# A change to a kernel

A Trainium2 kernel in Tile. Each change is traced through the code before it is run; then its result is given, and at the end why.

## The inputs

From the reference program:

~~~python
D_MODEL = 1024
BATCH = 1
SEQ = 512
DEPTH = 2
CHUNK = 64
N_META = 16
Q_BLOCK = 128
PAD = Q_BLOCK - N_META
N_A_LAYERS = DEPTH // 2
N_B_LAYERS = DEPTH - N_A_LAYERS
RMS_EPS = 1e-6
GN_EPS = 1e-5
ROPE_THETA = 10000.0
MASK_VALUE = -1e30
RET_HEADS = 4
RET_QK_DIM = D_MODEL // RET_HEADS
RET_V_DIM = 2 * D_MODEL // RET_HEADS
RET_IN = 2 * RET_HEADS * RET_QK_DIM + 2 * RET_HEADS * RET_V_DIM
MLA_HEADS = 8
MLA_NOPE = 128
MLA_ROPE = 64
MLA_V = 128
MLA_Q_RANK = 768
MLA_KV_RANK = 512
FFN_HIDDEN = ((8 * D_MODEL + 3 * 256 - 1) // (3 * 256)) * 256
kernel_name = "yoco_retention_mla_meta_chunk_causal_trunk"
_drawn_inputs = setup_inputs
def setup_inputs(seed: int = 0) -> dict:
    key = jax.random.key(seed)
    ks = jax.random.split(key, 24)
    f32 = jnp.float32
    res = (2 * DEPTH) ** -0.5
    def w(k, shape, fan_in, scale=1.0):
        return jax.random.normal(k, shape, f32) * (fan_in ** -0.5) * scale
    def gain(k, shape):
        return 1.0 + 0.02 * jax.random.normal(k, shape, f32)
    return {
        "x": jax.random.normal(ks[0], (BATCH, SEQ, D_MODEL), f32),
        "meta": jax.random.normal(ks[1], (N_META, D_MODEL), f32),
        "norm_mix_g": gain(ks[2], (DEPTH, D_MODEL)),
        "norm_ffn_g": gain(ks[3], (DEPTH, D_MODEL)),
        "ret_w_in": w(ks[4], (N_A_LAYERS, D_MODEL, RET_IN), D_MODEL),
        "ret_gn_g": gain(ks[5], (N_A_LAYERS, RET_HEADS * RET_V_DIM)),
        "ret_w_o": w(ks[6], (N_A_LAYERS, RET_HEADS * RET_V_DIM, D_MODEL), RET_HEADS * RET_V_DIM, res),
        "mla_norm_kv_g": gain(ks[7], (D_MODEL,)),
        "mla_w_kv_a": w(ks[8], (D_MODEL, MLA_KV_RANK + MLA_ROPE), D_MODEL),
        "mla_kv_a_norm_g": gain(ks[9], (MLA_KV_RANK,)),
        "mla_w_kv_b": w(ks[10], (MLA_KV_RANK, MLA_HEADS * (MLA_NOPE + MLA_V)), MLA_KV_RANK),
        "mla_w_q_a": w(ks[11], (N_B_LAYERS, D_MODEL, MLA_Q_RANK), D_MODEL),
        "mla_q_a_norm_g": gain(ks[12], (N_B_LAYERS, MLA_Q_RANK)),
        "mla_w_q_b": w(ks[13], (N_B_LAYERS, MLA_Q_RANK, MLA_HEADS * (MLA_NOPE + MLA_ROPE)), MLA_Q_RANK),
        "mla_w_o": w(ks[14], (N_B_LAYERS, MLA_HEADS * MLA_V, D_MODEL), MLA_HEADS * MLA_V, res),
        "ffn_w1": w(ks[15], (DEPTH, D_MODEL, FFN_HIDDEN), D_MODEL),
        "ffn_w3": w(ks[16], (DEPTH, D_MODEL, FFN_HIDDEN), D_MODEL),
        "ffn_w2": w(ks[17], (DEPTH, FFN_HIDDEN, D_MODEL), FFN_HIDDEN, res),
        "final_g": gain(ks[18], (D_MODEL,)),
    }
def setup_inputs(seed=0):
    import zlib
    import numpy as np
    out = dict(_drawn_inputs(seed))
    spreads = {}
    factors = {'norm_mix_g': 4.311,
     'norm_ffn_g': 5.255,
     'ret_gn_g': 8.0,
     'mla_norm_kv_g': 8.0,
     'mla_kv_a_norm_g': 8.0,
     'mla_q_a_norm_g': 8.0,
     'final_g': 2.907}
    for name, (base, spread) in spreads.items():
        noise = np.random.default_rng([zlib.crc32(name.encode()), seed]).standard_normal(out[name].shape)
        drawn = base * np.exp(spread * noise) if base else spread * noise
        out[name] = __import__('jax').numpy.asarray(drawn.astype(out[name].dtype))
    for name, factor in factors.items():
        out[name] = (out[name] * factor).astype(out[name].dtype)
    return out
~~~

## The kernel

This version passes the check below. Parts that the changes do not touch are left out, as marked.

~~~python
# ... lines 1 to 4 stand in the diff
import concourse.tile as tile
from concourse import mybir
from concourse.bass_utils import run_bass_kernel_spmd
F32 = mybir.dt.float32
F32R = mybir.dt.float32r
BF16 = mybir.dt.bfloat16
AF = mybir.ActivationFunctionType
ALU = mybir.AluOpType
AX = mybir.AxisListType
PSUM = bass.MemoryType.PSUM
P = 128
D = 1024
KD = D // P
SEQ = 512
META = 16
T = SEQ + META
HT = T // 2
CHUNK = 64
RH = 4
RDV = 512
MH = 8
NOPE = 128
ROPE = 64
QRANK = 768
KVRANK = 512
HID = 2816
KH = HID // P
XOFF = 144
TW = XOFF + SEQ
RMS_EPS = 1e-6
GN_EPS = 1e-5
MASK = -1e30
WC = 1024
SLOTS = 61
# ... lines 39 to 44 stand in the diff
        nc = self.nc
        self.cp = ctx.enter_context(tc.tile_pool(name="const", bufs=1))
        self.wp = ctx.enter_context(tc.tile_pool(name="wts", bufs=3))
        self.sp = ctx.enter_context(tc.tile_pool(name="acts", bufs=SLOTS))
        self.tp = ctx.enter_context(tc.tile_pool(name="temps", bufs=4))
        self.small = ctx.enter_context(tc.tile_pool(name="small", bufs=6))
        self.pp = ctx.enter_context(tc.tile_pool(name="psum", bufs=4, space=PSUM))
        self.n = 0
    def name(self, s):
        self.n += 1
        return f"{s}_{self.n}"
    def slot(self, dtype=F32):
        return self.sp.tile([P, T], dtype, tag="slot", name=self.name("s"))
    def temp(self):
        return self.tp.tile([P, T], F32, tag="tmp", name=self.name("t"))
    def ps(self):
        return self.pp.tile([P, 1024], F32, tag="ps", name=self.name("ps"))
    def const(self, shape, dtype=F32, name=None, src=None, eng=None):
        t = self.cp.tile(shape, dtype, tag=name, name=name)
        if src is not None:
            (eng or self.nc.gpsimd).dma_start(out=t, in_=src)
        return t
    @staticmethod
    def halves(ps):
        return ps.rearrange("p (h c) -> p h c", h=2)[:, :, :HT]
    @staticmethod
    def two(x):
        return x.rearrange("p (h c) -> p h c", h=2)
    def view(self, ps, full):
        return self.halves(ps) if full else ps[:, :SEQ]
    def cols(self, x, full):
        return self.two(x[:, :T]) if full else x[:, :SEQ]
    def tt(self, out, a, b, op):
        self.nc.vector.tensor_tensor(out=out, in0=a, in1=b, op=op)
    def split(self, hi, lo, src):
        self.nc.scalar.copy(out=hi, in_=src)
        self.tt(lo, src, hi.bitcast(F32), ALU.subtract)
    def split_scaled(self, hi, lo, src, scale):
# ... lines 83 to 94 stand in the diff
        for i, (p, q) in enumerate(((0, 0), (0, 1), (1, 0))):
            s, e = first and i == 0, last and i == 2
            if full:
                for h in range(2):
# ... lines 99 to 115 stand in the diff
    def square_add(self, acc, x, first):
        if first:
            self.nc.scalar.activation(out=acc, in_=x, func=AF.Square)
        else:
            t = self.temp()
            tv = t[:, : acc.shape[-1]]
            self.nc.scalar.activation(out=tv, in_=x, func=AF.Square)
            self.tt(acc, acc, tv, ALU.add)
    def colsum(self, acc, full):
        ps = self.ps()
        if full:
            for h in range(2):
                self.nc.tensor.matmul(ps[:, h * 512 : h * 512 + HT], self.ones, acc[:, h * HT : (h + 1) * HT],
                                      start=True, stop=True)
        else:
            self.nc.tensor.matmul(ps[:, :SEQ], self.ones, acc[:, :SEQ], start=True, stop=True)
        return ps
    def rstd(self, r, acc, n, eps, full):
        ps = self.colsum(acc, full)
        rv = self.cols(r, full)
        self.nc.scalar.activation(out=rv, in_=self.view(ps, full), func=AF.Sqrt, scale=1.0 / n, bias=eps)
        w = T if full else SEQ
        self.nc.vector.reciprocal(out=r[:, :w], in_=r[:, :w])
    def g(self, name, i):
        o = GAINS[name][0] + i
        return self.gains[:, o : o + 1]
    def run(self):
# ... lines 143 to 150 stand in the diff
        nc.vector.memset(self.eps_rms, RMS_EPS)
# ... lines 152 to 160 stand in the diff
        n = T if full else SEQ
        hi, lo = self.slot(F32R), self.slot(F32R)
        self.split_scaled(hi[:, :n], lo[:, :n], v, self.g(name, k))
# ... lines 164 to 176 stand in the diff
        pc = self.ps()
        for j in range(5):
            lo, n = (16 + P * j, P) if j < 4 else (0, META)
            nc.tensor.matmul(pc[:n, j : j + 1], acc[:, lo : lo + n], self.ones[:, 0:1], start=True, stop=True)
        nc.vector.memset(rc, 1.0)
        for lo, hi, n in ((0, 4, P), (4, 5, META)):
            nc.vector.tensor_scalar(out=rc[:n, lo:hi], in0=pc[:n, lo:hi], scalar1=1.0 / D, scalar2=RMS_EPS,
                                    op0=ALU.mult, op1=ALU.add)
        nc.vector.reciprocal(out=rc, in_=rc)
# ... lines 186 to 198 stand in the diff
            def silu_gate(m, ps):
                t = self.temp()
                self.tt(self.two(t), self.halves(ps), self.two(r), ALU.mult)
# ... lines 202 to 214 stand in the diff
            m1, m2 = self.temp(), self.temp()
            self.tt(self.two(m1), u, self.two(cu), ALU.mult)
            self.tt(self.two(m2), w, self.two(cw), ALU.mult)
            self.tt(m1, m1, m2, op)
            hi, lo = self.slot(F32R), self.slot(F32R)
            self.split(hi, lo, m1)
            out.append((hi, lo))
        return out
    def ret_values(self, hd, x):
        v = [(self.slot(F32R), self.slot(F32R)) for _ in range(5)]
        for c in range(2):
            src = self.a["w_v"][2 * hd + c]
            w = [self.weights(src[:, i * WC : (i + 1) * WC]) for i in range(2)]
            for j in range(5):
                t0, n = (META + P * j, P) if j < 4 else (0, META)
                ps = self.ps()
                for k in range(KD):
                    hi, lo = (u[:, (k % 4) * 256 : (k % 4 + 1) * 256] for u in w[k // 4])
                    for i, (p, q) in enumerate(((0, hi), (0, lo), (1, hi))):
                        self.nc.tensor.matmul(ps[:n, :256], x[k][p][:, t0 : t0 + n], q,
                                              start=k == 0 and i == 0, stop=k == KD - 1 and i == 2)
                cs = slice(c * 256, (c + 1) * 256)
                self.split(v[j][0][:n, cs], v[j][1][:n, cs], ps[:n, :256])
        return v
    def ret_scores(self, q, k, dec, decm, rc):
        nc = self.nc
        out = []
        for j in range(5):
# ... lines 243 to 252 left out
            c0 = hs[0] * HT
# ... lines 254 to 257 left out
            if len(hs) == 2:
                pv, tv, dv = self.halves(ps)[:n], self.two(t)[:n], self.two(table)
            else:
                pv, tv, dv = ps[:n, 512 : 512 + HT], t[:n, :w], table
# ... lines 262 to 266 left out
            else:
                hi, lo = self.slot(F32R), self.slot(F32R)
                off = 0
            self.split(hi[:n, off : off + w], lo[:n, off : off + w], t[:n, :w])
            out.append((hi, lo, off, hs, n))
        return out
    def ret_out(self, sc, v):
        o = []
        for vt in range(4):
            ps = self.ps()
            for half in range(2):
                js = [j for j in range(5) if half in sc[j][3]]
                for j in js:
                    hi, lo, off, hs, n = sc[j]
                    c0 = off + (half * HT if len(hs) == 2 else 0)
                    for i, (p, s) in enumerate(((0, hi), (0, lo), (1, hi))):
                        self.nc.tensor.matmul(ps[:, half * 512 : half * 512 + HT],
                                              v[j][p][:n, vt * P : (vt + 1) * P], s[:n, c0 : c0 + HT],
                                              start=j == js[0] and i == 0, stop=j == js[-1] and i == 2)
            t = self.slot()
# ... lines 287 to 307 stand in the diff
            self.tt(o[vt], o[vt], gate[vt], ALU.mult)
# ... lines 309 to 315 stand in the diff
            for i in range(2):
                m = 2 * mp + i
                ps = self.ps()
                for k in range(4):
                    c = slice((i * 4 + k) * P, (i * 4 + k + 1) * P)
# ... lines 321 to 333 stand in the diff
        def evac(m, ps):
            got.append(ps)
            if m % 2 == 0:
                return
            p1, p3 = got
            got.clear()
            t, u = self.temp(), self.temp()
            self.tt(self.cols(t, full), self.view(p1, full), rv, ALU.mult)
            self.tt(self.cols(u, full), self.view(p3, full), rv, ALU.mult)
            nc.scalar.activation(out=t[:, :n], in_=t[:, :n], func=AF.Silu)
            self.tt(u[:, :n], u[:, :n], t[:, :n], ALU.mult)
            hi, lo = self.slot(F32R), self.slot(F32R)
            self.split(hi[:, :n], lo[:, :n], u[:, :n])
            hid.append((hi, lo))
# ... lines 348 to 389 stand in the diff
        self.ident = self.const([P, P], name="ident", src=a["ident"])
        self.ma = self.const([P, P], BF16, name="ma")
        nc.vector.memset(self.ma, 0.0)
        nc.vector.memset(self.ma[0:1, 0:CHUNK], 1.0)
# ... lines 394 to 410 stand in the diff
                for k in range(4):
# ... lines 412 to 435 stand in the diff
        for k, z in enumerate(raw):
            self.nc.vector.scalar_tensor_tensor(out=z[:, :w], in0=z[:, :w], scalar=self.g(name, k), in1=r[:, :w],
                                                op0=ALU.mult, op1=ALU.mult)
            hi, lo = self.slot(F32R), self.slot(F32R)
# ... lines 440 to 449 stand in the diff
            for k in range(4):
                hi, lo = (u[:, k * 256 : (k + 1) * 256] for u in w)
# ... lines 452 to 466 stand in the diff
        for half, (cu, cw, op) in enumerate(((c, s, ALU.subtract), (s, c, ALU.add))):
            m1, m2 = self.temp()[:, :SEQ], self.temp()[:, :SEQ]
            self.tt(m1, p1, cu, ALU.mult)
            self.tt(m2, p2, cw, ALU.mult)
            self.tt(m1, m1, m2, op)
            hi, lo = self.slot(F32R), self.slot(F32R)
            self.split(hi[:, :SEQ], lo[:, :SEQ], m1)
# ... lines 474 to 541 stand in the diff
                                                in1=r[:, :SEQ], op0=ALU.mult, op1=ALU.mult)
            self.nc.sync.dma_start(out=self.a["outT"][:, k], in_=t[:, :SEQ])
def _blocks(w, cols=P):
    k, m = w.shape
    return np.ascontiguousarray(
        w.reshape(k // P, P, m // cols, cols).transpose(2, 1, 0, 3)).reshape(m // cols, P, k // P * cols)
def _angles(dim):
    inv = np.float32(1.0) / (np.float32(10000.0) ** (np.arange(0, dim, 2, dtype=np.float32) / np.float32(dim)))
    ang = np.arange(T, dtype=np.float32)[None, :] * inv.astype(np.float32)[:, None]
    return np.cos(ang).astype(np.float32), np.sin(ang).astype(np.float32)
def _constants():
    c, s = _angles(256)
    trig = np.stack([c, s], 1)
    c, s = _angles(ROPE)
    ktrig = np.concatenate([c, c, -s, s], 0)
    qtrig = np.stack([np.tile(c[:, META:], (4, 1)), np.tile(s[:, META:], (4, 1))], 1)
    gamma = 1.0 - 2.0 ** (-5.0 - np.arange(RH))
    m = np.arange(P)[:, None]
    x = np.arange(-XOFF, SEQ)[None, :]
    seen = x // CHUNK >= m // CHUNK
    decay = np.where(seen[None], gamma[:, None, None] ** np.abs(x - m)[None], 0.0) / 16.0
    t = np.arange(T)[None, :]
    mm = np.arange(META)[:, None]
# ... lines 565 to 568 left out
def _arrays(i):
# ... lines 570 to 573 left out
    gains = [i["norm_mix_g"][0], i["norm_ffn_g"][0], i["mla_norm_kv_g"], i["norm_mix_g"][1], i["norm_ffn_g"][1],
             i["final_g"], i["mla_kv_a_norm_g"], i["mla_q_a_norm_g"][0], i["ret_gn_g"][0]]
    a["gains"] = np.ascontiguousarray(np.concatenate(gains).reshape(NG, P).T)
    w = i["ret_w_in"][0]
    a["w_q"], a["w_k"], a["w_g"] = _blocks(w[:, :D]), _blocks(w[:, D : 2 * D]), _blocks(w[:, 4 * D :])
    a["w_v"] = _blocks(w[:, 2 * D : 4 * D], 256)
    wo = i["ret_w_o"][0].reshape(RH, 4, P, 4, 2, P)
    a["w_ro"] = np.ascontiguousarray(wo.transpose(0, 3, 2, 4, 1, 5)).reshape(RH, 4, P, WC)
    for n in range(2):
        w1, w3 = _blocks(i["ffn_w1"][n]), _blocks(i["ffn_w3"][n])
        a[f"w13_{n}"] = np.ascontiguousarray(np.stack([w1, w3], 1)).reshape(2 * KH, P, D)
        a[f"w2_{n}"] = np.stack([_blocks(z) for z in np.split(i["ffn_w2"][n], 2)])
    wk = i["mla_w_kv_a"]
    r1, r2 = wk[:, KVRANK : KVRANK + 32], wk[:, KVRANK + 32 :]
    a["w_kva"] = _blocks(np.concatenate([wk[:, :KVRANK], r1, r2, r2, r1], 1))
    kb = i["mla_w_kv_b"].reshape(KVRANK, MH, 2, NOPE)
    kk = kb[:, :, 0].reshape(4, P, 4, 2, NOPE).transpose(2, 1, 3, 0, 4)
    a["w_kbk"] = np.ascontiguousarray(kk).reshape(4, P, WC)
    a["w_kbv"] = _blocks(np.ascontiguousarray(kb[:, :, 1]).reshape(KVRANK, MH * NOPE), 256)
    a["w_qa"] = _blocks(i["mla_w_q_a"][0])
    qb = i["mla_w_q_b"][0].reshape(QRANK, MH, NOPE + ROPE)
# ... lines 595 to 601 stand in the diff
    nc = bacc.Bacc("TRN2", target_bir_lowering=False, num_devices=1)
    a = {k: nc.dram_tensor(k, v.shape, mybir.dt.from_np(v.dtype), kind="ExternalInput").ap()
         for k, v in arrays.items()}
    a["outT"] = nc.dram_tensor("outT", (P, KD, SEQ), F32, kind="ExternalOutput").ap()
    with tile.TileContext(nc) as tc:
        with ExitStack() as ctx:
            Kernel(ctx, tc, a).run()
    r = run_bass_kernel_spmd(nc, [arrays], core_ids=[0])
    out = np.asarray(r.results[0]["outT"]).transpose(1, 0, 2).reshape(D, SEQ)
    return np.ascontiguousarray(out.T)[None]
~~~

## The check

Each version is built for the chip and then run in the instruction-level simulator with its race detector on. The run must end, and the outputs must be finite and agree with the reference within bounds. A version can fail by a data race, a semaphore race, a deadlock, NaN or inf, wrong values, a read of memory that it has not written, or a refusal by the build. The simulator fills memory that was never written with NaN and refuses most reads of bytes that still belong to an earlier tile. Tile gives a tile its slot at its first write; tiles of one tag take their slots in the order in which the code first writes them, while other ready work may be reordered; a deadlock over slots is found when the kernel is built.

## Change 1, to the kernel above

~~~diff
--- before.py
+++ after.py
@@ -1,4 +1,5 @@
 from contextlib import ExitStack
+from functools import partial
 import numpy as np
 import concourse.bacc as bacc
 import concourse.bass as bass
@@ -39,6 +40,90 @@
 GAINS = {"mix0": (0, 8), "ffn0": (8, 8), "kv": (16, 8), "mix1": (24, 8), "ffn1": (32, 8),
          "final": (40, 8), "kva": (48, 4), "qa": (52, 6), "gn": (58, 16)}
 NG = 74
+def drain(steps):
+    for _ in steps:
+        pass
+class Filler:
+    def __init__(self, work):
+        self.work = work
+    def step(self):
+        while self.work:
+            first = next(iter(self.work))
+            try:
+                return next(self.work[first])
+            except StopIteration:
+                del self.work[first]
+    def until(self, name):
+        while name in self.work:
+            first = next(iter(self.work))
+            drain(self.work.pop(first))
+class Head:
+    def __init__(self, k, kn, v, vi, qn, qr, krh, krl):
+        self.k, self.nc = k, k.nc
+        self.kn, self.v, self.vi, self.qn, self.qr, self.krh, self.krl = kn, v, vi, qn, qr, krh, krl
+        self.p = [None] * 4
+    def scores(self, i):
+        nc = self.nc
+        scale = (NOPE + ROPE) ** -0.5
+        kn, qn = self.kn, self.qn
+        qs = slice(i * P, (i + 1) * P)
+        nk = META + P * (i + 1)
+        ps = self.k.ps()
+        spans = [(0, max(nk, 256))] if nk <= 512 else [(0, HT), (HT, HT)]
+        for b, (c0, w) in enumerate(spans):
+            out = ps[:, b * 512 : b * 512 + w]
+            cs = slice(c0, c0 + w)
+            terms = [(qn[0], kn[0]), (qn[0], kn[1]), (qn[1], kn[0]), (self.qr, self.krh), (self.qr, self.krl)]
+            m0 = nk - CHUNK - c0
+            masked = 0 <= m0 < w
+            for t, (x, y) in enumerate(terms):
+                nc.tensor.matmul(out, x[:, qs], y[:, cs], start=t == 0, stop=t == 4 and not masked)
+            if masked:
+                nc.tensor.matmul(ps[:, b * 512 + m0 : b * 512 + m0 + CHUNK], self.k.ma, self.k.mb,
+                                 start=False, stop=True)
+        one = len(spans) == 1
+        sv = ps[:, :nk] if one else self.k.halves(ps)
+        p = self.p[i] = self.k.temp()
+        pv = p[:, :nk] if one else self.k.two(p)
+        mx = self.k.small.tile([P, 4], F32, tag="mx", name=self.k.name("mx"))
+        nc.vector.tensor_reduce(out=mx[:, 0:1], in_=sv, op=ALU.max, axis=AX.X if one else AX.XY)
+        nc.vector.tensor_scalar(out=mx[:, 1:2], in0=mx[:, 0:1], scalar1=-scale, scalar2=None, op0=ALU.mult)
+        nc.scalar.activation(out=pv, in_=sv, func=AF.Exp, scale=scale, bias=mx[:, 1:2], accum_out=mx[:, 2:3])
+        nc.vector.reciprocal(out=mx[:, 3:4], in_=mx[:, 2:3])
+        nc.vector.tensor_scalar(out=p[:, :nk], in0=p[:, :nk], scalar1=mx[:, 3:4], scalar2=None, op0=ALU.mult)
+    def weights(self, i):
+        k, nc, p = self.k, self.nc, self.p[i]
+        qs = slice(i * P, (i + 1) * P)
+        if i == 0:
+            self.ph = k.tp.tile([P, 4, SEQ], F32R, tag="pth", name=k.name("pth"), bufs=1)
+            self.pl = k.tp.tile([P, 4, SEQ], F32R, tag="ptl", name=k.name("ptl"), bufs=1)
+            self.mh, self.ml = (z[:META, 2:4, 0:256] for z in (self.ph, self.pl))
+            for z in (self.ph, self.pl):
+                nc.vector.memset(z.bitcast(F32)[:, 3, 256:384], 0.0)
+        pt = k.ps()
+        for j in range(i + 1):
+            nc.tensor.transpose(pt[:, j * P : (j + 1) * P], p[:, META + j * P : META + (j + 1) * P], k.ident)
+        nc.tensor.transpose(pt[:META, 512 : 512 + P], p[:, :META], k.ident)
+        ptv = pt[:, : (i + 1) * P].rearrange("p (j q) -> p j q", q=P)
+        k.split(self.ph[:, : i + 1, qs], self.pl[:, : i + 1, qs], ptv)
+        qm = slice(i % 2 * P, i % 2 * P + P)
+        k.split(self.mh[:, i // 2, qm], self.ml[:, i // 2, qm], pt[:META, 512 : 512 + P])
+    def values(self):
+        k, nc = self.k, self.nc
+        po = k.ps()
+        for j in range(5):
+            vh, vl = (u[:, self.vi * P : (self.vi + 1) * P] for u in self.v[j])
+            if j < 4:
+                q0 = min(j, 2) * P
+                parts = [(po[:, q0:SEQ], self.ph[:, j, q0:], self.pl[:, j, q0:])]
+            else:
+                parts = [(po[:, c * 256 : (c + 1) * 256], self.mh[:, c], self.ml[:, c]) for c in range(2)]
+            for out, ph, pl in parts:
+                for t, (x, y) in enumerate(((vh, ph), (vh, pl), (vl, ph))):
+                    nc.tensor.matmul(out, x, y, start=j == 0 and t == 0, stop=j == 4 and t == 2)
+        hi, lo = k.slot(F32R), k.slot(F32R)
+        k.split(hi[:, :SEQ], lo[:, :SEQ], po[:, :SEQ])
+        return hi, lo
 class Kernel:
     def __init__(self, ctx, tc, a):
         self.tc, self.nc, self.a = tc, tc.nc, a
@@ -83,12 +168,14 @@
         self.nc.scalar.activation(out=hi, in_=src, func=AF.Copy, scale=scale)
         self.nc.vector.scalar_tensor_tensor(
             out=lo, in0=src, scalar=scale, in1=hi.bitcast(F32), op0=ALU.mult, op1=ALU.subtract)
-    def weights(self, src, n=WC):
+    def weights(self, src, n=WC, pieces=1):
         raw = self.wp.tile([P, WC], F32, tag="raw", name=self.name("raw"))
-        self.nc.sync.dma_start(out=raw[:, :n], in_=src)
         hi = self.wp.tile([P, WC], F32R, tag="whi", name=self.name("whi"))
         lo = self.wp.tile([P, WC], F32R, tag="wlo", name=self.name("wlo"))
-        self.split(hi[:, :n], lo[:, :n], raw[:, :n])
+        for i in range(pieces):
+            c = slice(i * n // pieces, (i + 1) * n // pieces)
+            self.nc.sync.dma_start(out=raw[:, c], in_=src[:, c])
+            self.split(hi[:, c], lo[:, c], raw[:, c])
         return hi, lo
     def mm(self, ps, w, x, first, last, full):
         mm = self.nc.tensor.matmul
@@ -99,17 +186,24 @@
                     mm(ps[:, h * 512 : h * 512 + HT], w[p], x[q][:, h * HT : (h + 1) * HT], start=s, stop=e)
             else:
                 mm(ps[:, :SEQ], w[p], x[q], start=s, stop=e)
-    def gemm(self, src, m0, nm, x, full, chunk_k=8, evac=None, sizes=None):
+    def gemm(self, src, m0, nm, x, full, chunk_k=8, evac=None, abreast=1, pieces=1):
         nk = len(x)
-        for m in range(m0, m0 + nm):
-            ps = self.ps()
+        m = m0
+        while m < m0 + nm:
+            ms = range(m, m + (abreast if m == m0 else 1))
+            ps = [self.ps() for _ in ms]
             for k0 in range(0, nk, chunk_k):
                 k1 = min(nk, k0 + chunk_k)
-                hi, lo = self.weights(src[m][:, k0 * P : k1 * P], (k1 - k0) * P)
+                ws = [self.weights(src[i][:, k0 * P : k1 * P], (k1 - k0) * P, pieces) for i in ms]
                 for k in range(k0, k1):
                     c = slice((k - k0) * P, (k - k0 + 1) * P)
-                    self.mm(ps, (hi[:, c], lo[:, c]), self.pair(x[k], full), k == 0, k == nk - 1, full)
-            evac(m, ps)
+                    xk = self.pair(x[k]() if callable(x[k]) else x[k], full)
+                    for p, (hi, lo) in zip(ps, ws):
+                        self.mm(p, (hi[:, c], lo[:, c]), xk, k == 0, k == nk - 1, full)
+            for i, p in zip(ms, ps):
+                evac(i, p)
+            m = ms[-1] + 1
+            yield
     def pair(self, x, full):
         n = T if full else SEQ
         return x[0][:, :n], x[1][:, :n]
@@ -143,8 +237,8 @@
         nc, a = self.nc, self.a
         self.h = [self.const([P, T], name=f"h{k}") for k in range(KD)]
         for k in range(KD):
-            nc.sync.dma_start(out=self.h[k], in_=a["xT"][:, k])
-        self.gains = self.const([P, NG], name="gains", src=a["gains"])
+            nc.gpsimd.dma_start(out=self.h[k], in_=a["xT"][:, k])
+        self.gains = self.const([P, NG], name="gains", src=a["gains"], eng=nc.scalar)
         self.ones = self.const([P, P], name="ones")
         nc.vector.memset(self.ones, 1.0)
         self.eps_rms = self.const([P, 1], name="eps_rms")
@@ -152,9 +246,9 @@
         self.eps_gn = self.const([P, 1], name="eps_gn")
         nc.vector.memset(self.eps_gn, GN_EPS)
         self.retention()
-        self.ffn(0, True)
+        self.ffn(0, True, self.prep_mla)
         self.mla()
-        self.ffn(1, False)
+        self.ffn(1, False, self.prep_final)
         self.finish()
     def prep(self, k, name, acc, full):
         v = self.h[k] if full else self.h[k][:, META:]
@@ -164,13 +258,38 @@
         if acc is not None:
             self.square_add(acc[:, :n], v, k == 0)
         return hi, lo
+    def prep_ffn(self, layer, k):
+        if k == 0:
+            self.acc, self.x = self.slot(), []
+        self.x.append(self.prep(k, f"ffn{layer}", self.acc, layer == 0))
+    def prep_mla(self, k):
+        if k == 0:
+            self.acc, self.x, self.xq = self.slot(), [], []
+        self.x.append(self.prep(k, "kv", self.acc, True))
+        self.xq.append(self.prep(k, "mix1", None, False))
+    def prep_final(self, k):
+        if k == 0:
+            self.acc = self.slot()
+        self.square_add(self.acc[:, :SEQ], self.h[k][:, META:], k == 0)
     def retention(self):
         nc, a = self.nc, self.a
-        acc = self.slot()
-        x = [self.prep(k, "mix0", acc, True) for k in range(KD)]
+        x = [None] * KD
+        def first(k):
+            if x[k] is None:
+                x[k] = self.prep(k, "mix0", None, True)
+            return x[k]
+        pk, pq = [], []
+        drain(self.gemm(a["w_k"], 0, 2, [partial(first, k) for k in range(KD)], True,
+                        evac=lambda m, ps: pk.append(ps), abreast=2, pieces=4))
         ct, st = self.slot(), self.slot()
         nc.gpsimd.dma_start(out=ct, in_=a["trig"][:, 0])
         nc.gpsimd.dma_start(out=st, in_=a["trig"][:, 1])
+        acc = self.slot()
+        for k in range(KD):
+            self.square_add(acc, self.h[k], k == 0)
+        k = self.rotate(pk, ct, st)
+        queries = self.gemm(a["w_q"], 0, 2, x, True, evac=lambda m, ps: pq.append(ps))
+        next(queries)
         r = self.slot()
         self.rstd(r, acc, D, self.eps_rms[:, 0:1], True)
         rc = self.const([P, 5], name="rc")
@@ -186,13 +305,21 @@
         cr, sr = self.slot(), self.slot()
         self.tt(cr, ct, r, ALU.mult)
         self.tt(sr, st, r, ALU.mult)
+        project = None
         for hd in range(RH):
             dec = self.tp.tile([P, TW], F32, tag="pth", name=self.name("dec"), bufs=1)
             nc.gpsimd.dma_start(out=dec, in_=a["decay"][hd])
             decm = self.tp.tile([META, T], F32, tag="ptl", name=self.name("decm"), bufs=1)
             nc.gpsimd.dma_start(out=decm, in_=a["decay_meta"][hd])
-            k = self.rotated(a["w_k"], hd, x, ct, st)
-            q = self.rotated(a["w_q"], hd, x, cr, sr)
+            if hd:
+                pk, pq = [], []
+                drain(self.gemm(a["w_k"], 2 * hd, 2, x, True, evac=lambda m, ps: pk.append(ps)))
+                next(project)
+                k = self.rotate(pk, ct, st)
+                drain(project)
+                queries = self.gemm(a["w_q"], 2 * hd, 2, x, True, evac=lambda m, ps: pq.append(ps))
+            drain(queries)
+            q = self.rotate(pq, cr, sr)
             v = self.ret_values(hd, x)
             sc = self.ret_scores(q, k, dec, decm, rc)
             gate = []
@@ -202,13 +329,16 @@
                 s = self.slot()
                 nc.scalar.activation(out=s, in_=t, func=AF.Silu)
                 gate.append(s)
-            self.gemm(a["w_g"], 4 * hd, 4, x, True, evac=silu_gate)
+            gates = self.gemm(a["w_g"], 4 * hd, 4, x, True, evac=silu_gate)
+            next(gates)
             o = self.ret_out(sc, v)
-            y = self.group_norm(hd, o, gate)
-            self.ret_project(hd, y)
-    def rotated(self, src, hd, x, c, s):
-        got = []
-        self.gemm(src, 2 * hd, 2, x, True, evac=lambda m, ps: got.append(ps))
+            y = []
+            for _ in self.group_norm(hd, o, gate, y):
+                next(gates, None)
+            drain(gates)
+            project = self.ret_project(hd, y)
+        drain(project)
+    def rotate(self, got, c, s):
         p1, p2 = (self.halves(p) for p in got)
         out = []
         for (u, cu), (w, cw), op in (((p1, c), (p2, s), ALU.subtract), ((p1, s), (p2, c), ALU.add)):
@@ -287,21 +417,23 @@
             self.nc.scalar.copy(out=self.two(t), in_=self.halves(ps))
             o.append(t)
         return o
-    def group_norm(self, hd, o, gate):
+    def group_norm(self, hd, o, gate, y):
         nc = self.nc
         s = self.temp()
         self.tt(s, o[0], o[1], ALU.add)
         self.tt(s, s, o[2], ALU.add)
         self.tt(s, s, o[3], ALU.add)
+        yield
         mu = self.halves(self.colsum(s, True))
         sq = self.temp()
         for vt in range(4):
             ov = self.two(o[vt])
             nc.vector.scalar_tensor_tensor(out=ov, in0=mu, scalar=-1.0 / RDV, in1=ov, op0=ALU.mult, op1=ALU.add)
             self.square_add(sq, o[vt], vt == 0)
+        yield
         rs = self.temp()
         self.rstd(rs, sq, RDV, self.eps_gn[:, 0:1], True)
-        y = []
+        yield
         for vt in range(4):
             nc.vector.scalar_tensor_tensor(out=o[vt], in0=o[vt], scalar=self.g("gn", 4 * hd + vt), in1=rs,
                                            op0=ALU.mult, op1=ALU.mult)
@@ -309,7 +441,6 @@
             hi, lo = self.slot(F32R), self.slot(F32R)
             self.split(hi, lo, o[vt])
             y.append((hi, lo))
-        return y
     def ret_project(self, hd, y):
         for mp in range(KD // 2):
             hi, lo = self.weights(self.a["w_ro"][hd, mp])
@@ -321,13 +452,14 @@
                     self.mm(ps, (hi[:, c], lo[:, c]), y[k], k == 0, k == 3, True)
                 hv = self.two(self.h[m])
                 self.tt(hv, self.halves(ps), hv, ALU.add)
-    def ffn(self, layer, full):
+                if hd == RH - 1:
+                    self.prep_ffn(0, m)
+                yield
+    def ffn(self, layer, full, prep):
         nc, a = self.nc, self.a
         n = T if full else SEQ
-        acc = self.slot()
-        x = [self.prep(k, f"ffn{layer}", acc, full) for k in range(KD)]
+        acc, x = self.acc, self.x
         r = self.slot()
-        self.rstd(r, acc, D, self.eps_rms[:, 0:1], full)
         rv = self.cols(r, full)
         hid = []
         got = []
@@ -348,42 +480,22 @@
         def add(m, ps):
             hv = self.two(self.h[m]) if full else self.h[m][:, META:]
             self.tt(hv, self.view(ps, full), hv, ALU.add)
+            if part:
+                prep(m)
         for part in range(2):
             hid.clear()
-            self.gemm(a[f"w13_{layer}"], part * KH, KH, x, full, evac=evac)
-            self.gemm(a[f"w2_{layer}"][part], 0, KD, list(hid), full, chunk_k=6, evac=add)
+            up = self.gemm(a[f"w13_{layer}"], part * KH, KH, x, full, evac=evac)
+            if part == 0:
+                next(up)
+                self.rstd(r, acc, D, self.eps_rms[:, 0:1], full)
+            drain(up)
+            drain(self.gemm(a[f"w2_{layer}"][part], 0, KD, list(hid), full, chunk_k=6, evac=add))
     def mla(self):
         nc, a = self.nc, self.a
-        acc = self.slot()
-        xkv = [self.prep(k, "kv", acc, True) for k in range(KD)]
-        xq = [self.prep(k, "mix1", None, False) for k in range(KD)]
+        acc, xkv, xq = self.acc, self.x, self.xq
         r = self.slot()
-        self.rstd(r, acc, D, self.eps_rms[:, 0:1], True)
-        craw = []
-        def evac_kv(m, ps):
-            t = self.slot()
-            self.tt(self.two(t), self.halves(ps), self.two(r), ALU.mult)
-            craw.append(t)
-        self.gemm(a["w_kva"], 0, 5, xkv, True, evac=evac_kv)
-        kr = craw.pop()
         ktr = self.slot()
         nc.gpsimd.dma_start(out=ktr, in_=a["ktrig"])
-        t, u = self.temp(), self.temp()
-        self.tt(t[0:ROPE], kr[0:ROPE], ktr[0:ROPE], ALU.mult)
-        self.tt(u[0:ROPE], kr[ROPE:P], ktr[ROPE:P], ALU.mult)
-        self.tt(t[0:ROPE], t[0:ROPE], u[0:ROPE], ALU.add)
-        krh, krl = self.slot(F32R), self.slot(F32R)
-        self.split(krh[0:ROPE], krl[0:ROPE], t[0:ROPE])
-        for z in (krh, krl):
-            nc.gpsimd.dma_start(out=z[ROPE:P], in_=z[0:ROPE])
-        qraw = []
-        def evac_q(m, ps):
-            z = self.slot()
-            self.tt(z[:, :SEQ], ps[:, :SEQ], r[:, META:], ALU.mult)
-            qraw.append(z)
-        self.gemm(a["w_qa"], 0, QRANK // P, xq, False, evac=evac_q)
-        ckv = self.normed(craw, "kva", KVRANK, True)
-        cq = self.normed(qraw, "qa", QRANK, False)
         qtr = [self.slot(), self.slot()]
         for i in range(2):
             nc.gpsimd.dma_start(out=qtr[i][:, :SEQ], in_=a["qtrig"][:, i])
@@ -394,17 +506,41 @@
         self.mb = self.const([P, CHUNK], BF16, name="mb")
         nc.vector.memset(self.mb, 0.0)
         nc.vector.memset(self.mb[0:1, :], MASK)
-        att = []
-        qrope = None
-        for pr in range(MH // 2):
-            kn, qn = [], []
-            def into(lst, w, full):
-                def evac(m, ps):
-                    hi, lo = self.slot(F32R), self.slot(F32R)
-                    self.split(self.cols(hi, full), self.cols(lo, full), self.view(ps, full)) if full else \
-                        self.split(hi[:, :SEQ], lo[:, :SEQ], ps[:, :SEQ])
-                    lst.append((hi, lo))
-                return evac
+        craw, qraw = [], []
+        kacc, qacc = self.slot(), self.slot()
+        def evac_kv(m, ps):
+            t = self.slot()
+            self.tt(self.two(t), self.halves(ps), self.two(r), ALU.mult)
+            craw.append(t)
+            if m < 4:
+                self.square_add(kacc, t, m == 0)
+        def evac_q(m, ps):
+            z = self.slot()
+            self.tt(z[:, :SEQ], ps[:, :SEQ], r[:, META:], ALU.mult)
+            qraw.append(z)
+            self.square_add(qacc[:, :SEQ], z[:, :SEQ], m == 0)
+        steps = self.gemm(a["w_kva"], 0, 5, xkv, True, evac=evac_kv)
+        next(steps)
+        self.rstd(r, acc, D, self.eps_rms[:, 0:1], True)
+        drain(steps)
+        steps = self.gemm(a["w_qa"], 0, QRANK // P, xq, False, evac=evac_q)
+        next(steps)
+        kr = craw.pop()
+        t, u = self.temp(), self.temp()
+        self.tt(t[0:ROPE], kr[0:ROPE], ktr[0:ROPE], ALU.mult)
+        self.tt(u[0:ROPE], kr[ROPE:P], ktr[ROPE:P], ALU.mult)
+        self.tt(t[0:ROPE], t[0:ROPE], u[0:ROPE], ALU.add)
+        krh, krl = self.slot(F32R), self.slot(F32R)
+        self.split(krh[0:ROPE], krl[0:ROPE], t[0:ROPE])
+        for z in (krh, krl):
+            nc.gpsimd.dma_start(out=z[ROPE:P], in_=z[0:ROPE])
+        ckv = self.normed(craw, kacc, "kva", KVRANK, True)
+        drain(steps)
+        kv = [None] * (MH // 2)
+        qn = [None] * MH
+        cq, qrope, att = [], [None, None], []
+        def keys_values(pr):
+            kn = []
             whi, wlo = self.weights(a["w_kbk"][pr])
             for i in range(2):
                 ps = self.ps()
@@ -412,24 +548,75 @@
                     c = slice((i * 4 + k) * P, (i * 4 + k + 1) * P)
                     self.mm(ps, (whi[:, c], wlo[:, c]), ckv[k], k == 0, k == 3, True)
                 hi, lo = self.slot(F32R), self.slot(F32R)
-                nc.scalar.copy(out=self.two(hi), in_=self.halves(ps))
-                self.tt(self.two(lo), self.halves(ps), self.two(hi.bitcast(F32)), ALU.subtract)
+                self.split(self.two(hi), self.two(lo), self.halves(ps))
                 kn.append((hi, lo))
-            v = self.mla_values(pr, ckv)
-            self.gemm(a["w_qbn"], 2 * pr, 2, cq, False, evac=into(qn, SEQ, False))
-            if pr % 2 == 0:
-                qrope = self.mla_qrope(pr // 2, cq, qtr)
-            for i in range(2):
-                att.append(self.attend(kn[i], v, i, qn[i], qrope[(2 * pr + i) % 4], krh, krl))
-        def add(m, ps):
-            hv = self.h[m][:, META:]
-            self.tt(hv, ps[:, :SEQ], hv, ALU.add)
-        self.gemm(a["w_mo"], 0, KD, att, False, evac=add)
-    def normed(self, raw, name, n, full):
+                yield
+            v = []
+            kv[pr] = kn, v
+            yield from self.mla_values(pr, ckv, v)
+        def query(n):
+            def evac(m, ps):
+                hi, lo = self.slot(F32R), self.slot(F32R)
+                self.split(hi[:, :SEQ], lo[:, :SEQ], ps[:, :SEQ])
+                qn[n] = hi, lo
+            yield from self.gemm(a["w_qbn"], n, 1, cq, False, evac=evac)
+        def rotary(g):
+            got = []
+            yield from self.gemm(a["w_qbr"], 2 * g, 2, cq, False, evac=lambda m, ps: got.append(ps[:, :SEQ]))
+            qrope[g] = self.rotate_queries(got, qtr)
+        def project(pr):
+            for g in range(2):
+                w = self.weights(a["w_mo"][pr, g])
+                for m in range(4 * g, 4 * g + 4):
+                    ps = self.ps()
+                    for k in range(2):
+                        c = slice((m % 4 * 2 + k) * P, (m % 4 * 2 + k + 1) * P)
+                        self.mm(ps, (w[0][:, c], w[1][:, c]), self.pair(att[2 * pr + k], False), k == 0, k == 1, False)
+                    hv = self.h[m][:, META:]
+                    self.tt(hv, ps[:, :SEQ], hv, ALU.add)
+                    if pr == MH // 2 - 1:
+                        self.prep_ffn(1, m)
+                    yield
+        first = keys_values(0)
+        next(first)
+        cq += self.normed(qraw, qacc, "qa", QRANK, False)
+        drain(first)
+        for w in (query(0), rotary(0), rotary(1), query(1)):
+            drain(w)
+        order = {"kv1": keys_values(1), "q2": query(2), "q3": query(3), "kv2": keys_values(2), "q4": query(4),
+                 "q5": query(5), "p0": project(0), "kv3": keys_values(3), "q6": query(6), "q7": query(7),
+                 "p1": project(1), "p2": project(2)}
+        filler = Filler(order)
+        prev = None
+        for n in range(MH):
+            pr, i = divmod(n, 2)
+            filler.until(f"q{n}")
+            kn, v = kv[pr]
+            cur = Head(self, kn[i], v, i, qn[n], qrope[n // 4][n % 4], krh, krl)
+            cur.scores(0)
+            filler.step()
+            if prev:
+                prev.weights(3)
+            filler.step()
+            cur.scores(1)
+            if prev:
+                att.append(prev.values())
+            filler.step()
+            cur.scores(2)
+            cur.weights(0)
+            filler.step()
+            cur.scores(3)
+            cur.weights(1)
+            filler.step()
+            cur.weights(2)
+            prev = cur
+        prev.weights(3)
+        filler.step()
+        att.append(prev.values())
+        filler.until("p2")
+        drain(project(3))
+    def normed(self, raw, acc, name, n, full):
         w = T if full else SEQ
-        acc = self.slot()
-        for k, z in enumerate(raw):
-            self.square_add(acc[:, :w], z[:, :w], k == 0)
         r = self.slot()
         self.rstd(r, acc, n, self.eps_rms[:, 0:1], full)
         out = []
@@ -440,10 +627,10 @@
             self.split(hi[:, :w], lo[:, :w], z[:, :w])
             out.append((hi, lo))
         return out
-    def mla_values(self, pr, ckv):
+    def mla_values(self, pr, ckv, out):
         w = self.weights(self.a["w_kbv"][pr])
-        v = [(self.slot(F32R), self.slot(F32R)) for _ in range(3)]
-        out = []
+        v = [(self.slot(F32R), self.slot(F32R)) for _ in range(2)]
+        vm = self.slot(F32R)
         for j in range(5):
             t0, n = (META + P * j, P) if j < 4 else (0, META)
             ps = self.ps()
@@ -452,15 +639,15 @@
                 for i, (p, q) in enumerate(((0, hi), (0, lo), (1, hi))):
                     self.nc.tensor.matmul(ps[:n, :256], ckv[k][p][:, t0 : t0 + n], q,
                                           start=k == 0 and i == 0, stop=k == 3 and i == 2)
-            c = (j % 2) * 256
-            hi, lo = (u[:n, c : c + 256] for u in v[j // 2])
+            if j < 4:
+                c = (j % 2) * 256
+                hi, lo = (u[:, c : c + 256] for u in v[j // 2])
+            else:
+                hi, lo = vm[:n, :256], vm[:n, 256:512]
             self.split(hi, lo, ps[:n, :256])
             out.append((hi, lo))
-        return out
-    def mla_qrope(self, g, cq, tr):
-        nc = self.nc
-        got = []
-        self.gemm(self.a["w_qbr"], 2 * g, 2, cq, False, evac=lambda m, ps: got.append(ps[:, :SEQ]))
+            yield
+    def rotate_queries(self, got, tr):
         p1, p2 = got
         c, s = (z[:, :SEQ] for z in tr)
         heads = [self.slot(F32R) for _ in range(4)]
@@ -474,68 +661,11 @@
             for j in range(4):
                 for part, z in enumerate((hi, lo)):
                     to = part * 64 + half * 32
-                    nc.gpsimd.dma_start(out=heads[j][to : to + 32, :SEQ], in_=z[32 * j : 32 * j + 32, :SEQ])
+                    self.nc.gpsimd.dma_start(out=heads[j][to : to + 32, :SEQ], in_=z[32 * j : 32 * j + 32, :SEQ])
         return heads
-    def attend(self, kn, v, vi, qn, qr, krh, krl):
-        nc = self.nc
-        scale = (NOPE + ROPE) ** -0.5
-        pth = self.tp.tile([P, 4, SEQ], F32R, tag="pth", name=self.name("pth"), bufs=1)
-        ptl = self.tp.tile([P, 4, SEQ], F32R, tag="ptl", name=self.name("ptl"), bufs=1)
-        pmh, pml = self.slot(F32R), self.slot(F32R)
-        for z in (pth, ptl):
-            nc.vector.memset(z.bitcast(F32)[:, 3, 256:384], 0.0)
-        for i in range(4):
-            qs = slice(i * P, (i + 1) * P)
-            nk = META + P * (i + 1)
-            ps = self.ps()
-            spans = [(0, max(nk, 256))] if nk <= 512 else [(0, HT), (HT, HT)]
-            for b, (c0, w) in enumerate(spans):
-                out = ps[:, b * 512 : b * 512 + w]
-                cs = slice(c0, c0 + w)
-                terms = [(qn[0], kn[0]), (qn[0], kn[1]), (qn[1], kn[0]), (qr, krh), (qr, krl)]
-                m0 = nk - CHUNK - c0
-                masked = 0 <= m0 < w
-                for t, (x, y) in enumerate(terms):
-                    nc.tensor.matmul(out, x[:, qs], y[:, cs], start=t == 0, stop=t == 4 and not masked)
-                if masked:
-                    nc.tensor.matmul(ps[:, b * 512 + m0 : b * 512 + m0 + CHUNK], self.ma, self.mb,
-                                     start=False, stop=True)
-            if len(spans) == 1:
-                sv = ps[:, :nk]
-            else:
-                sv = self.halves(ps)
-            p = self.temp()
-            pv = p[:, :nk] if len(spans) == 1 else self.two(p)
-            mx = self.small.tile([P, 4], F32, tag="mx", name=self.name("mx"))
-            nc.vector.tensor_reduce(out=mx[:, 0:1], in_=sv, op=ALU.max, axis=AX.X if len(spans) == 1 else AX.XY)
-            nc.vector.tensor_scalar(out=mx[:, 1:2], in0=mx[:, 0:1], scalar1=-scale, scalar2=None, op0=ALU.mult)
-            nc.scalar.activation(out=pv, in_=sv, func=AF.Exp, scale=scale, bias=mx[:, 1:2], accum_out=mx[:, 2:3])
-            nc.vector.reciprocal(out=mx[:, 3:4], in_=mx[:, 2:3])
-            nc.vector.tensor_scalar(out=p[:, :nk], in0=p[:, :nk], scalar1=mx[:, 3:4], scalar2=None, op0=ALU.mult)
-            pt = self.ps()
-            for j in range(i + 1):
-                nc.tensor.transpose(pt[:, j * P : (j + 1) * P], p[:, META + j * P : META + (j + 1) * P], self.ident)
-            nc.tensor.transpose(pt[:META, 512 : 512 + P], p[:, :META], self.ident)
-            ptv = pt[:, : (i + 1) * P].rearrange("p (j q) -> p j q", q=P)
-            self.split(pth[:, : i + 1, qs], ptl[:, : i + 1, qs], ptv)
-            self.split(pmh[:META, qs], pml[:META, qs], pt[:META, 512 : 512 + P])
-        po = self.ps()
-        for j in range(5):
-            q0 = 0 if j == 4 else min(j, 2) * P
-            n = META if j == 4 else P
-            vh, vl = (u[:, vi * P : (vi + 1) * P] for u in v[j])
-            ph, pl = (pmh[:META, :SEQ], pml[:META, :SEQ]) if j == 4 else (pth[:, j, q0:], ptl[:, j, q0:])
-            for t, (x, y) in enumerate(((vh, ph), (vh, pl), (vl, ph))):
-                nc.tensor.matmul(po[:, q0:SEQ], x, y, start=j == 0 and t == 0, stop=j == 4 and t == 2)
-        hi, lo = self.slot(F32R), self.slot(F32R)
-        self.split(hi[:, :SEQ], lo[:, :SEQ], po[:, :SEQ])
-        return hi, lo
     def finish(self):
-        acc = self.slot()
-        for k in range(KD):
-            self.square_add(acc[:, :SEQ], self.h[k][:, META:], k == 0)
         r = self.slot()
-        self.rstd(r, acc, D, self.eps_rms[:, 0:1], False)
+        self.rstd(r, self.acc, D, self.eps_rms[:, 0:1], False)
         for k in range(KD):
             t = self.slot()
             self.nc.vector.scalar_tensor_tensor(out=t[:, :SEQ], in0=self.h[k][:, META:], scalar=self.g("final", k),
@@ -595,7 +725,8 @@
     a["w_qbn"] = _blocks(np.ascontiguousarray(qb[:, :, :NOPE]).reshape(QRANK, MH * NOPE))
     qr = qb[:, :, NOPE:].reshape(QRANK, 2, 4, 2, 32).transpose(0, 1, 3, 2, 4)
     a["w_qbr"] = _blocks(np.ascontiguousarray(qr).reshape(QRANK, 512))
-    a["w_mo"] = _blocks(i["mla_w_o"][0])
+    wo = i["mla_w_o"][0].reshape(4, 2, P, 2, 4, P)
+    a["w_mo"] = np.ascontiguousarray(wo.transpose(0, 3, 2, 4, 1, 5)).reshape(4, 2, P, WC)
     return a
 def kernel(**inputs):
     arrays = _arrays(inputs)
~~~

### Trace

1. Hunks in order.
- Import of `partial`.
- New `drain`, `Filler`, `Head`. These touch PSUM tag `ps`, temps tag `tmp`, `pth`/`ptl` (bufs=1) and `mx`.
- `weights` gains `pieces`; tags `raw`, `whi`, `wlo`.
- `gemm` becomes a generator with `abreast`; it evacuates, then yields.
- `run`: loads of `h` move to gpsimd and of `gains` to scalar; `ffn` takes a `prep`.
- `prep_ffn`, `prep_mla`, `prep_final`: slots `self.acc`, `self.x`, `self.xq`.
- `retention`: lazy `x`, early key gemm, delayed `acc`, `project` carried over to the next head.
- `rotate`, `group_norm`, `ret_project`: the last two become generators.
- `ffn`: `rstd` moves after the first gemm step.
- `mla`: `r`, `kacc`, `qacc`, a reordered `rstd`, fillers, per-pair projection.
- `normed` takes `acc`; `mla_values` uses `vm`; `rotate_queries`; `attend` removed; `finish` uses `self.acc`.
- `w_mo` is laid out anew as [4, 2, P, 1024].

2. `weights` with `pieces=4`, n=1024: the slices are 0:256, 256:512, 512:768, 768:1024. Each is loaded and split, so every 128-column block of `hi`/`lo` is written before its matmul. With `pieces=1`, n=768 (`w_qa`), the slice is 0:768 as before. With `abreast=2` two weight sets are live against three buffers. Nothing is left open here.

3. Retention start. `partial(first, k)` is called in `xk = self.pair(x[k]() if callable(x[k]) else x[k], full)`. `first` fills the list `x` with (hi, lo) pairs, so the later `self.gemm(a["w_q"], 0, 2, x, ...)` sees tuples. `pk` holds two PSUM tiles, freed in `rotate(pk, ct, st)`, which needs `ct` and `st` only, both loaded just before. Does the early `next(queries)` read `r`? Its evac is `pq.append(ps)`, which reads nothing. `acc` is filled by eight `square_add` calls before `rstd` and before the `pc` matmuls. The first query tile, the `rstd` sum and `pc` make three of four PSUM tiles.

4. Head loop. For hd=1: `pk, pq = [], []`, two key tiles in PSUM, then `next(project)` takes a third and `rotate` frees two. The lambdas look up `pk` and `pq` when called, and the names are rebound before the new gemms are created, so no list is mixed. `project` holds one weight set across its yield, and only `rotate` comes between. Slots at that point: 16 for x, then ct, st, cr, sr, r (21), `y` 8 and k 4, making 33 of 61.

5. `group_norm` with gates. One gate is made by `next(gates)`, then three by the yields of `for _ in self.group_norm(...)`. After the third yield `gate` has four entries, before `self.tt(o[vt], o[vt], gate[vt], ALU.mult)`. `mu` lives in PSUM between two yields only. The live temps are at most `s` or `sq`/`rs` plus a silu or square temp, within four.

6. Last head: `ret_project` calls `prep_ffn(0, m)` right after h[m] gets its last addition. `acc` and 16 x slots join `y` 8 and at most 21 others: 46 of 61.

7. `ffn`. `r = self.slot()` is written only by `self.rstd(r, acc, ...)`, now after `next(up)`. Could that first step read `r`? evac for m=0 does `got.append(ps)`, then `if m % 2 == 0: return`. The multiplies by `rv` come at m=1, in `drain(up)`, after `rstd`. The held `got` tile plus the sum make two PSUM tiles. This closes on the early return. In part 1, `prep_mla` adds 1 + 16 + 16 slots beside 22 for `hid`: 55 of 61, with the old x last read by the up gemm.

8. `mla` makes the same move, with another evac. The lines are:
`r = self.slot()`
`steps = self.gemm(a["w_kva"], 0, 5, xkv, True, evac=evac_kv)`
`next(steps)`
`self.rstd(r, acc, D, self.eps_rms[:, 0:1], True)`
Does the first step read `r`? By hand, m=0: `ms = range(0, 1)`, one PSUM tile, one weight set of 1024 columns, 8 × 3 × 2 matmuls, then `for i, p in zip(ms, ps): evac(i, p)`, and only after that `yield`. So `evac_kv(0, ps)` is traced inside `next(steps)`. Its first work is `self.tt(self.two(t), self.halves(ps), self.two(r), ALU.mult)`. There is no early return; m=0 is treated like m=1.

9. Who wrote `r` by then? Between `r = self.slot()` and `next(steps)` stand the `ktr` and `qtr` loads, the constants, and the creation of `kacc` and `qacc`. None writes `r`. `self.acc` from `prep_mla` is a different tile, and the `r` of `ffn` is another local. The first write is the Sqrt activation in `rstd`, issued after the multiply. Tile orders accesses as traced: the multiply is a read before any write, and the later activation can only be ordered behind it as a write after a read. So no dependency can supply the value. As a tile gets its slot at its first write, the multiply asks for bytes the tile does not yet own. If bytes were supplied anyway, they would be those of an earlier slot tile or never written.

10. Does the defect reach results? craw[0] would be built from it, and `square_add(kacc, t, True)` would spread it to the whole kva normalisation, so keys and values of every head would be wrong. The first offence is the read itself. m=1 to 4 run in `drain(steps)` after `rstd` and are sound. For `w_qa`, `next(steps)` reads `r` in `evac_q`, but `rstd` is by then issued.

11. Remaining places: `Head`. `mh` is `[:META, 2:4, 0:256]` of `ph`. The main splits write blocks 0..i in columns i·128 onwards: block 2 from column 256, block 3 from 384, and the memset covers block 3 256:384. `values` reads block 2 and block 3 from `q0`=256, so the meta area is disjoint. Meta queries 0:256 lie in `mh[:, 0]` (i=0, 1) and 256:512 in `mh[:, 1]` (i=2, 3), each written before `values`.

12. `pth` with one buffer: `prev.values()` stands before `cur.weights(0)`, so the first write follows the last read in code order. Temps: p1, p2, p3 are live after `scores(3)`, three of four; query and project(0..2) fillers use none. `values` starts its group on all 512 columns at j=0, so the partial columns of j=1 to 3 accumulate; at j=4 each of the two meta parts has a `stop` of its own.

13. Fillers: `until("q2")` drains kv1 and q2 in dictionary order before head 2 needs them, and p0 needs att[0] and att[1]. `until("q4")` drains up to q4, which precedes p0. Head 3's pass appends att[2]; p0 comes after `q5` in the dictionary, so it can start only once q5 is spent. From head 2's second step on, att[1] exists, and at most five steps per head make an earlier p0 impossible: kv1 and kv2 have seven steps each. This closes by that count.

14. Weighing: the read of `r` in `evac_kv(0)` is certain on every schedule, as it is fixed by the trace order. Nothing earlier in the build is at fault in the printed lines. It may surface as an unwritten-tile complaint while building, or, if slot and read wait on each other, as a deadlock; by its nature it is a read of memory that nothing wrote. The forecast is failure by such a read.

Verdict before the run: it reads memory that it has not written, or goes out of bounds (chance of passing: 4 in 100).

### Result

The version read memory that it had not written, or went out of bounds.

~~~text
RuntimeError: Attempt to read data for sbuf tensor s_1082_9355 (id: 889) accessed memory that's potentially conflicting with
  - s_664_5342 (line 142, 
~~~

## Why change 1 failed

Another version passed the same check. Against the failing version:

~~~diff
--- before.py
+++ after.py
@@ -118,9 +118,9 @@
                 parts = [(po[:, q0:SEQ], self.ph[:, j, q0:], self.pl[:, j, q0:])]
             else:
                 parts = [(po[:, c * 256 : (c + 1) * 256], self.mh[:, c], self.ml[:, c]) for c in range(2)]
-            for out, ph, pl in parts:
+            for c, (out, ph, pl) in enumerate(parts):
                 for t, (x, y) in enumerate(((vh, ph), (vh, pl), (vl, ph))):
-                    nc.tensor.matmul(out, x, y, start=j == 0 and t == 0, stop=j == 4 and t == 2)
+                    nc.tensor.matmul(out, x, y, start=j == 0 and t == 0, stop=j == 4 and c == 1 and t == 2)
         hi, lo = k.slot(F32R), k.slot(F32R)
         k.split(hi[:, :SEQ], lo[:, :SEQ], po[:, :SEQ])
         return hi, lo
@@ -519,10 +519,8 @@
             self.tt(z[:, :SEQ], ps[:, :SEQ], r[:, META:], ALU.mult)
             qraw.append(z)
             self.square_add(qacc[:, :SEQ], z[:, :SEQ], m == 0)
-        steps = self.gemm(a["w_kva"], 0, 5, xkv, True, evac=evac_kv)
-        next(steps)
         self.rstd(r, acc, D, self.eps_rms[:, 0:1], True)
-        drain(steps)
+        drain(self.gemm(a["w_kva"], 0, 5, xkv, True, evac=evac_kv))
         steps = self.gemm(a["w_qa"], 0, QRANK // P, xq, False, evac=evac_q)
         next(steps)
         kr = craw.pop()
~~~

The rule, from the code and the message: a tile must be written before it is read. In `mla`, `r = self.slot()` is first written by `self.rstd(r, acc, ...)`. The failing version runs `next(steps)` before it. `gemm` calls `evac(i, p)` before `yield`, so `evac_kv(0, ps)` issues `self.tt(self.two(t), self.halves(ps), self.two(r), ALU.mult)` while `r` has never been written.

The message names a read of slot tile `s_1082_9355` whose bytes may still be `s_664_5342`'s. It does not name the variable, but the names carry the count `self.n`. From the `r` of `ffn(0, ...)` to the `r` of `mla` the printed code makes 418 names, and 1082 less 664 is 418: the tile read fits the `r` of `mla`, and the tile in conflict fits the `r` of `ffn`, since all slot tiles share 61 places.

The starting kernel called `rstd` before that gemm. `ffn` keeps the later call safely because its evac returns when `m % 2 == 0`.

The repair puts `self.rstd(r, acc, D, self.eps_rms[:, 0:1], True)` before `drain(self.gemm(a["w_kva"], ...))`. This cures the fault: the factor now exists when the multiply is issued. The other lines that differ set `stop` only on the last meta matmul in `values`; they write PSUM and have no part in a message about an SBUF slot tile. A chip would be harmed too (not run): the code computes the factor only after the multiply, so craw[0] and `kacc`, hence all keys and values, would use stale bytes.

The trace in hindsight. The forecast was right, by the right cause. Steps 8 and 9 decided it: evac precedes `yield`, and nothing writes `r` before.

Step 2 is false in "n=768 (`w_qa`)": `xq` has eight blocks, so `w_qa` is loaded with n=1024; 768 belongs to `w_qbn`, `w_qbr` and the first chunk of `w2`. Its conclusion about the slices holds.

Step 13 is false in "`until("q2")` drains kv1 and q2": head 0 takes five kv1 steps; head 1 takes the last two, then q2, q3 and one of kv2, so q2 is already gone and the call does nothing. "`until("q4")` drains up to q4" is false likewise: head 3 takes kv2's seventh step, q4, q5 and two of p0. "From head 2's second step on, att[1] exists" is false: the append follows the second step, so the third is first. Its conclusion holds.

The result settles step 14's doubt: a read, not a deadlock.

To carry over. When a computation is moved behind the first `next` of a generator, check whether its callback runs before the `yield` and reads the result. The same move can be safe in one function, where the callback returns early, and wrong in another.
